# A change to a kernel

A Trainium2 kernel in raw Bass. Each change is traced through the code before it is run; then its result is given, and at the end why.

## The inputs

From the reference program:

~~~python
D_MODEL = 1024
BATCH = 1
SEQ = 256
DEPTH = 2
HEAD_DIM = 64
ROPE_THETA = 10000.0
NORM_EPS = 1e-6
Q_BLOCK = 128
D_FF = 2816
A_HEADS = 4
IDX_HEADS = 4
IDX_DIM = 64
DSA_TOPK_MAX = 256
B_HEADS = 4
MOBA_BLOCK = 256
MOBA_TOPK = 3
C_HEADS = 8
C_GROUPS = 2
C_REP = C_HEADS // C_GROUPS
CMP_BLOCK = 32
CMP_STRIDE = 16
CMP_HIDDEN = 128
SLC_BLOCK = 64
SLC_TOPN = 16
WINDOW = 512
FORCE_SCORE = 1e30
N_BRANCH = 3
A_WIDTH = A_HEADS * HEAD_DIM
B_WIDTH = B_HEADS * HEAD_DIM
C_WIDTH = C_HEADS * HEAD_DIM
IN_SIZES = (A_WIDTH, 2 * HEAD_DIM, IDX_HEADS * IDX_DIM, IDX_DIM, IDX_HEADS, 3 * B_WIDTH, C_WIDTH, 6 * C_GROUPS * HEAD_DIM, 3 * C_HEADS, N_BRANCH * D_MODEL)
IN_COLS = sum(IN_SIZES)
kernel_name = 'hybrid_dsa_moba_nsa_macaron'
_drawn_inputs = setup_inputs
def setup_inputs(seed: int = 0) -> dict:
    key = jax.random.key(seed)
    k = jax.random.split(key, 22)
    L, D = DEPTH, D_MODEL
    def nrm(kk, shape, fan_in):
        return jax.random.normal(kk, shape, jnp.float32) * (fan_in ** -0.5)
    def gain(kk, shape):
        return 1.0 + 0.05 * jax.random.normal(kk, shape, jnp.float32)
    cmp_in = CMP_BLOCK * HEAD_DIM
    return {
        'x': jax.random.normal(k[0], (BATCH, SEQ, D), jnp.float32),
        'ffn1_norm': gain(k[1], (L, D)),
        'ffn1_w_gate': nrm(k[2], (L, D, D_FF), D),
        'ffn1_w_up': nrm(k[3], (L, D, D_FF), D),
        'ffn1_w_down': nrm(k[4], (L, D_FF, D), D_FF),
        'mix_norm': gain(k[5], (L, D)),
        'w_in': nrm(k[6], (L, D, IN_COLS), D),
        'cmp_pos_k': 0.1 * jax.random.normal(k[7], (L, CMP_BLOCK, HEAD_DIM), jnp.float32),
        'cmp_w1_k': nrm(k[8], (L, cmp_in, CMP_HIDDEN), cmp_in),
        'cmp_w2_k': nrm(k[9], (L, CMP_HIDDEN, HEAD_DIM), CMP_HIDDEN),
        'cmp_pos_v': 0.1 * jax.random.normal(k[10], (L, CMP_BLOCK, HEAD_DIM), jnp.float32),
        'cmp_w1_v': nrm(k[11], (L, cmp_in, CMP_HIDDEN), cmp_in),
        'cmp_w2_v': nrm(k[12], (L, CMP_HIDDEN, HEAD_DIM), CMP_HIDDEN),
        'w_branch_a': nrm(k[13], (L, A_WIDTH, D), A_WIDTH),
        'w_branch_b': nrm(k[14], (L, B_WIDTH, D), B_WIDTH),
        'w_branch_c': nrm(k[15], (L, C_WIDTH, D), C_WIDTH),
        'w_out': nrm(k[16], (L, D, D), D),
        'ffn2_norm': gain(k[17], (L, D)),
        'ffn2_w_gate': nrm(k[18], (L, D, D_FF), D),
        'ffn2_w_up': nrm(k[19], (L, D, D_FF), D),
        'ffn2_w_down': nrm(k[20], (L, D_FF, D), D_FF),
        'final_norm': gain(k[21], (D,)),
    }
def setup_inputs(seed=0):
    import zlib
    import numpy as np
    out = dict(_drawn_inputs(seed))
    spreads = {}
    factors = {'cmp_pos_k': 8.0}
    for name, (base, spread) in spreads.items():
        noise = np.random.default_rng([zlib.crc32(name.encode()), seed]).standard_normal(out[name].shape)
        drawn = base * np.exp(spread * noise) if base else spread * noise
        out[name] = jnp.asarray(drawn.astype(out[name].dtype))
    for name, factor in factors.items():
        out[name] = (out[name] * factor).astype(out[name].dtype)
    return out
~~~

## The kernel

This version passes the check below. Parts that the changes do not touch are left out, as marked.

~~~python
from contextlib import ExitStack
import numpy as np
import concourse.bass as bass
from concourse import mybir
F32 = mybir.dt.float32
F32R = mybir.dt.float32r
BF16 = mybir.dt.bfloat16
ALU = mybir.AluOpType
ACT = mybir.ActivationFunctionType
AX_X = mybir.AxisListType.X
ds = bass.ds
P = 128
SEQ, D, DFF, DEPTH = 256, 1024, 2816, 2
NT = SEQ // P
KD = D // P
HD = 64
EPS = 1e-6
ATT_SCALE = HD ** -0.5
IDX_SCALE = (4 * HD) ** -0.5
TOPK = SEQ // 4
NCMP, CMP_STRIDE, CMP_BLOCK = 15, 16, 32
CPAD = 16
# ... lines 23 to 30 left out
SLAB = 2048
FSTEP = 256
NSTEP = DFF // FSTEP
FFN_SLABS = 3 * NSTEP
MIX_SLABS = 33
LAYER_SLABS = 2 * FFN_SLABS + MIX_SLABS
# ... lines 37 to 40 left out
NQB, NKB, NRB = 10, 8, 18
# ... lines 42 to 57 left out
ENDS = ["B", "W0", "W1", "A"]
SLOTS = [0, 1, 2, 3, 4, 5, 6, None, 7, None]
def pair_at(e):
    return SLOTS[e] if 0 <= e < len(SLOTS) else None
# ... lines 62 to 67 stand in the diff
          w_branch_a, w_branch_b, w_branch_c, w_out, ffn2_w_gate, ffn2_w_up, ffn2_w_down, final_norm,
          rows_dram, cos_t, sin_t, out):
    ctx = ExitStack()
    with ctx:
        def sb(name, shape, dt=F32):
            return ctx.enter_context(nc.sbuf_tensor(name, shape, dt))
        def sem(name):
            return ctx.enter_context(nc.semaphore(name))
        raw = sb("raw", [P, 3, SLAB])
# ... lines 77 to 79 left out
        ht_hi = sb("ht_hi", [P, KD, SEQ], F32R)
        ht_lo = sb("ht_lo", [P, KD, SEQ], F32R)
        at_hi = sb("at_hi", [P, 2, SEQ], F32R)
        at_lo = sb("at_lo", [P, 2, SEQ], F32R)
        scr = sb("scr", [P, 4 * SEQ])
# ... lines 85 to 88 left out
        gr = sb("gates", [P, NT * 3 * D])
# ... lines 90 to 99 left out
        w1 = [[v.rearrange("p (j c) -> p j c", j=8) for v in halves] for halves in
              ((w1_k[:, :], gr[:, 512:1536]),
               (prob_all[:, 1024:2048], p_t[:, 0:2, :].rearrange("p f c -> p (f c)")))]
        pc_t = w1_k[:, 0:SEQ]
        qn_t = prob[:, 1, 512:1536].rearrange("p (b c) -> p b c", b=4)
        bt_hi = sb("bt_hi", [P, 2, SEQ], F32R)
        bt_lo = sb("bt_lo", [P, 2, SEQ], F32R)
# ... lines 107 to 112 stand in the diff
        ident_b = sb("ident_b", [P, P], BF16)
        fold = sb("fold", [P, 64])
        cmask = sb("cmask", [P, NT, SEQ])
        cmask_b = sb("cmask_b", [P, NT, SEQ], BF16)
# ... lines 117 to 123 left out
        msq = sb("msq", [P, NT])
        mhalf = sb("mhalf", [P, NT])
        rstd = sb("rstd", [P, NT])
# ... lines 127 to 141 left out
        ps = ctx.enter_context(nc.psum_tensor("ps", [P, 8, 512], F32))
# ... lines 143 to 152 left out
        raw_in = [sem(f"raw_in{n}") for n in range(3)]
        hi_done = sem("hi_done")
        lo_done = sem("lo_done")
        slab_used = sem("slab_used")
        waited = sem("waited")
        x_in_sb = [sem(f"x_in{n}") for n in range(3)]
# ... lines 159 to 164 stand in the diff
        tables_in = sem("tables_in")
        setup_pe = sem("setup_pe")
        setup_v = sem("setup_v")
        setup_g = sem("setup_g")
        setup_w = sem("setup_w")
        w1_in = [sem(f"w1_in{v}") for v in range(2)]
        compressed_ps = sem("compressed_ps")
        x_new = sem("x_new")
        xt_ps = sem("xt_ps")
        hth = sem("hth")
        htl = sem("htl")
        ssq_done = sem("ssq_done")
        rstd_ready = sem("rstd_ready")
        sub_out = sem("sub_out")
# ... lines 179 to 198 left out
        o_ps = sem("o_ps")
        heads_hi = sem("heads_hi")
        ot_ps = sem("ot_ps")
        ot_h = sem("ot_h")
# ... lines 203 to 213 stand in the diff
            return of(s)[1] % 3
        def wait_raw(eng, l, s):
            i, c = of(s)
            eng.wait_ge(raw_in[c % 3], l * (32 * LAYER_SLABS // 3) + i * 32 + 32 * (c // 3 + 1))
        def wait_used(eng, l, s):
            i, c = of(s)
            eng.wait_ge(slab_used, l * LAYER_SLABS + i * 3 + (c + 1 + 3))
        def wait_hi(eng, l, s):
            i, c = of(s)
            eng.wait_ge(hi_done, l * LAYER_SLABS + i * 3 + c + 1)
        def wait_lo(eng, l, s):
            i, c = of(s)
            eng.wait_ge(lo_done, l * LAYER_SLABS + i * 3 + c + 1 + 3)
        def piece_cols(p):
            return slice(p[1] * 512, (p[1] + p[2]) * 512)
        def apart(eng):
            eng.sem_inc(waited, 1)
# ... lines 231 to 257 left out
        HID_T, K_OUT, V_OUT = slice(256, 320), slice(320, 352), slice(352, 416)
# ... lines 259 to 274 left out
        def copy_fill(copy, f):
            bank = 4 + f % 4
            if f >= len(FILLS):
                v = f - len(FILLS)
                src = ps[:, bank, :].rearrange("p (g c) -> p g c", g=2)
# ... lines 280 to 289 left out
            if k0 == k1:
                copy(q_t[:, b0:b0 + 2, :].rearrange("p b c -> p (b c)"), ps[:, bank, :], ATT_SCALE if k0 == "qs" else 1.0)
                return
            for j, (kind, b) in enumerate(FILLS[f][1:]):
                src = ps[:, bank, j * SEQ:(j + 1) * SEQ]
                if kind == "k":
                    copy(k_t[:, b, :], src, 1.0)
                else:
                    copy(q_t[:, b, :], src, ATT_SCALE if kind == "qs" else 1.0)
        def load_x(eng, n):
# ... lines 300 to 311 stand in the diff
            count = [0]
            def step(ins, name=None):
                count[0] += 1
                ins.then_inc(v_step, 1)
# ... lines 316 to 327 left out
            def convert_piece(p):
                s, c = p[0], piece_cols(p)
                if p[:2] in PIECE:
                    dve.wait_ge(first_in[PIECE[p[:2]]], 32)
                    dve.wait_ge(first_hi, PIECE[p[:2]] + 1)
                else:
                    wait_raw(dve, 0, s)
                    wait_hi(dve, 0, s)
                nc.vector.tensor_tensor(wlo[:, s, c], raw[:, s, c], whi[:, s, c].bitcast(F32), ALU.subtract)\
# ... lines 337 to 345 stand in the diff
            def residual(l, n, bank0, factor, last_slab, banks=None):
                for g in range(4):
                    if g == 2 and banks:
                        convert(l, last_slab + 2)
                        prep(l, n + 1, banks, [0])
                    half, t = g // 2, g % 2
                    if g < 3:
                        dve.wait_ge(sub_out, (l * 3 + n) * 3 + g + 1)
                    else:
                        wait_used(dve, l, last_slab)
                    xv = x[:, t, half * 512:(half + 1) * 512]
                    nc.vector.scalar_tensor_tensor(xv, ps[:, bank0 + g, :], factor, xv, ALU.mult,
                                                   ALU.add).then_inc(x_new, 1)
                if banks:
                    prep(l, n + 1, banks, [1])
            def products(l, f, i):
                r = l * 2 + f
                for t in range(NT):
# ... lines 364 to 367 left out
                    nc.vector.scalar_tensor_tensor(act[:, t, :], ps[:, bank, FSTEP:2 * FSTEP], rstd[:, t:t + 1],
                                                   sg[:, t, :], ALU.mult, ALU.mult).then_inc(act_done, 1)
            def act_rest(l, f, i):
                dve.wait_ge(ath, (l * 2 + f) * NSTEP + i + 1)
                hi, lo = act_parts(i)
                nc.vector.tensor_tensor(lo, ps[:, 2, :], hi.bitcast(F32), ALU.subtract).then_inc(atl, 1)
            def ffn(l, f):
                n, s0 = 2 * f, f * (FFN_SLABS + MIX_SLABS)
# ... lines 376 to 384 left out
                dve.wait_ge(rstd_ready, (l * 3 + n) * 3 + 3)
# ... lines 386 to 388 left out
                def one(i, end=False):
                    r, c = (0, 3 * i) if isinstance(i, int) else (i, 0)
                    convert(l, (r, s0 + c + 1))
                    convert(l, (r, s0 + c + 2))
# ... lines 393 to 395 left out
                    if not end:
                        convert(l, (r, s0 + c + 3))
                    if not isinstance(i, int):
                        act_rest(l, f, i)
# ... lines 400 to 406 stand in the diff
                dve.wait_ge(proj_done, l * 12 + 2 * u + 2)
                for c0, nh, b0, dup in ROPE[u]:
                    src = pr[:, :, c0:c0 + nh * HD].rearrange("p t (h c) -> p t h c", h=nh)
# ... lines 410 to 463 left out
            def compressed_out(l):
                dve.wait_ge(cmp_ps, l * 3 + 3)
                src = ps[:, 7, K_OUT].rearrange("p (g c) -> p g c", g=2)
# ... lines 467 to 540 left out
            def branch_out(l, br, order, pieces=range(4)):
                for g in pieces:
                    half, t = g // 2, g % 2
                    if g < 3:
                        dve.wait_ge(y_ps, l * 9 + order * 3 + g + 1)
                    else:
                        wait_used(dve, l, FFN_SLABS + (M_BR, M_BR + 2, M_BR + 3)[order])
                    dve.wait_ge(gate_ready, l * 12 + 4 * br + 2 * half + t + 1)
# ... lines 549 to 562 left out
            def mixer(l):
# ... lines 564 to 591 left out
                done = 0
# ... lines 593 to 629 left out
                branch_out(l, 0, 2, range(3, 4))
                convert(l, S + 30)
                for n in range(2, 4):
                    turned_rest(l, n)
# ... lines 634 to 641 stand in the diff
                count[0] = 0
                ffn(l, 0)
                mixer(l)
                ffn(l, 1)
# ... lines 646 to 655 stand in the diff
            def step(ins):
                n[0] += 1
                ins.then_inc(setup_g, 1)
            def own():
                pool.wait_ge(setup_g, n[0])
            step(nc.gpsimd.memset(mhalf[:, :], -0.5))
# ... lines 662 to 690 left out
            for part in x_in_sb:
                pool.wait_ge(part, 16)
            pool.sem_inc(x_new, 4)
            def norm(p):
                pool.wait_ge(ssq_done, p * NT + NT)
                apart(pool)
                nc.gpsimd.tensor_scalar(msq[:, :], ssq[:, :], 1.0 / D, EPS, ALU.mult, ALU.add).then_inc(rstd_ready, 1)
                pool.wait_ge(rstd_ready, p * 3 + 1)
                nc.gpsimd.tensor_tensor(rstd[:, :], msq[:, :], mhalf[:, :], ALU.pow).then_inc(rstd_ready, 1)
                pool.wait_ge(rstd_ready, p * 3 + 2)
                apart(pool)
                nc.gpsimd.tensor_scalar(hrstd[:, :], rstd[:, :], 0.5, None, ALU.mult).then_inc(rstd_ready, 1)
            for l in range(DEPTH):
                norm(l * 3)
                norm(l * 3 + 1)
                for w in range(6):
                    for t in range(NT):
                        pool.wait_ge(gate_t, l * 12 + 2 * w + t + 1)
                        apart(pool)
                        gv = gate[:, t, w // 2, (w % 2) * 512:(w % 2 + 1) * 512]
                        nc.gpsimd.tensor_scalar(gv, gv, 0.5, 0.5, ALU.mult, ALU.add).then_inc(gate_ready, 1)
                for g in range(4):
                    half, t = g // 2, g % 2
                    wait_step(pool, l, ("gated", 2, g))
# ... lines 715 to 737 stand in the diff
                wait_used(eng, l, (i, c - 3))
                n = slot(s)
                nc.scalar.activation(whi[:, n, 0:w], raw[:, n, 0:w], ACT.Copy).then_inc(hi_done, 1)
            def convert_piece(p):
                s, c = p[0], piece_cols(p)
                if p[:2] in PIECE:
                    eng.wait_ge(first_in[PIECE[p[:2]]], 32)
                else:
                    wait_raw(eng, 0, s)
                nc.scalar.activation(whi[:, s, c], raw[:, s, c], ACT.Copy)\
                    .then_inc(first_hi if p[:2] in PIECE else hi_done, 1)
            def squares(p):
                for t in range(NT):
                    nc.scalar.activation(p_t[:, t, :].bitcast(BF16), x[:, t, :], ACT.Square,
# ... lines 752 to 759 stand in the diff
                    squares(l * 3 + n)
            def silu(l, f, i, first):
                r, s0 = l * 2 + f, f * (FFN_SLABS + MIX_SLABS)
                wait_used(eng, l, s0 + 1 if first else s0 + 3 * i if isinstance(i, int) else (i, s0))
                for t in range(NT):
                    if not first:
                        eng.wait_ge(act_done, r * (2 * NSTEP) + i * 2 + t - 1)
                    nc.scalar.activation(sg[:, t, :], ps[:, t + (first_bank(f) if first else 0), 0:FSTEP], ACT.Silu,
                                         scale=rstd[:, t:t + 1]).then_inc(silu_done, 1)
            def act_round(l, f, i):
                eng.wait_ge(at_ps, (l * 2 + f) * NSTEP + i + 1)
                nc.scalar.activation(act_parts(i)[0], ps[:, 2, :], ACT.Copy).then_inc(ath, 1)
            def ffn(l, f):
                n, s0 = 2 * f, f * (FFN_SLABS + MIX_SLABS)
# ... lines 774 to 787 left out
                eng.wait_ge(rstd_ready, (l * 3 + n) * 3 + 3)
# ... lines 789 to 804 left out
            def project_out(l, u):
                w = 512 if u < 5 else LASTU
                wait_used(eng, l, FFN_SLABS + (2 * u + 1 if u < 5 else 12))
                for t in range(NT):
                    nc.scalar.activation(pr[:, t, u * 512:u * 512 + w], ps[:, 2 * (u % 2) + t, 0:w], ACT.Copy,
                                         scale=rstd[:, t:t + 1]).then_inc(proj_done, 1)
            def gates(l, w):
                wait_used(eng, l, FFN_SLABS + 14 + 2 * w)
                for t in range(NT):
                    nc.scalar.activation(gate[:, t, w // 2, (w % 2) * 512:(w % 2 + 1) * 512], ps[:, t, :], ACT.Tanh,
                                         scale=hrstd[:, t:t + 1]).then_inc(gate_t, 1)
            def exps(l, e, before=None):
                pair, b = PAIRS[e], e % 2
                if pair == "I":
                    eng.wait_ge(sc_ps, l * len(PAIRS) + e + 1)
                    for t in range(NT):
                        o = prob_view(b, t).rearrange("p (j e) c -> p j e c", e=2)
                        ins = nc.scalar.activation(o, score_views(t), ACT.Relu, scale=IDX_SCALE)
                    ins.then_inc(exp_done, 1)
# ... lines 824 to 831 left out
                for t in range(NT):
# ... lines 833 to 836 left out
                    for h in range(4):
                        ins = nc.scalar.activation(prob_view(b, t)[:, h, :], score_head(t, h), ACT.Exp,
                                                   bias=nmax[:, b, 4 * t + h:4 * t + h + 1],
                                                   accum_out=den[:, b, 4 * t + h:4 * t + h + 1])
                    ins.then_inc(exp_half, 1)
            def prob_out(l, e, f):
                eng.wait_ge(pt_ps, l * PT_LAYER + fills_before(e) + f + 1)
                if PAIRS[e] == "C":
                    nc.scalar.activation(pc_t, ps[:, pt_bank(e, f), 0:SEQ], ACT.Copy).then_inc(pt_a, 1)
# ... lines 846 to 848 left out
                nc.scalar.activation(p_t[:, f, :], ps[:, pt_bank(e, f), :], ACT.Copy).then_inc(pt_a, 1)
            def heads_out(l, n):
                eng.wait_ge(o_ps, l * 6 + products_to(PAIRS.index(ENDS[n])))
                if n >= 2:
                    wait_used(eng, l, FFN_SLABS + 24)
                hi = heads_parts(n)[0]
                nc.scalar.activation(hi[:, :, :].rearrange("p j c -> p (j c)"), ps[:, heads_bank(n), :],
                                     ACT.Copy).then_inc(heads_hi, 1)
            def turned(l, n):
                k, bank = 2 * n, 4 + n
                eng.wait_ge(ot_ps, l * 4 + n + 1)
                nc.scalar.activation(ht_hi[:, k:k + 2, :].rearrange("p k c -> p (k c)"), ps[:, bank, :],
                                     ACT.Copy).then_inc(ot_h, 1)
            def mixer(l):
# ... lines 863 to 865 left out
                for m in range(2, 14):
                    convert(l, S + m, last_width.get(S + m, SLAB))
                    if m == 3:
                        eng.wait_ge(rstd_ready, (l * 3 + 1) * 3 + 3)
# ... lines 870 to 872 left out
                for f in range(0, NFILL, 2):
                    if f == T1 + 1:
                        convert(l, S + 14)
                        eng.wait_ge(proj_done, l * 12 + 12)
                        nc.scalar.activation(cgt[:, :, :], pr[:, :, C_G:C_G + 24], ACT.Tanh,
                                             scale=0.5).then_inc(cg_done, 1)
# ... lines 879 to 887 left out
                nc.scalar.activation(hid3[:, :], hid2[:, :], ACT.Tanh, scale=0.7978845608028654).then_inc(gelu_t, 1)
# ... lines 889 to 917 left out
            def warm_up():
                nc.scalar.activation(warm[:, :], mhalf[:, 0:1], ACT.Silu).then_inc(warmed, 1)
            copied = []
            eng.wait_ge(setup_g, SETUP_WARM)
            warm_up()
            for l in range(DEPTH):
# ... lines 924 to 935 stand in the diff
                nc.tensor.matmul(o, xh, wh, start=start, stop=False)
                nc.tensor.matmul(o, xh, wl, start=False, stop=False)
                return nc.tensor.matmul(o, xl, wh, start=False, stop=stop)
# ... lines 939 to 941 left out
            def prep(l, n, banks, blocks=range(4)):
                for b in blocks:
                    if l == n == 0:
                        pe.wait_ge(x_in_sb[min(b, 2)], 16)
                    else:
                        pe.wait_ge(x_new, (l * 3 + n) * 4 + 2 * (b // 2) + 2)
                    if b >= 2:
# ... lines 949 to 956 stand in the diff
                    ready(l, s)
                wv = whi[:, slot(s), 0:nk * width].rearrange("p (k c) -> p k c", k=nk)
                wr = wlo[:, slot(s), 0:nk * width].rearrange("p (k c) -> p k c", k=nk)
                for kk in range(nk):
                    k = k0 + kk
                    if halfway and kk == at:
                        halfway()
                    if pieces and (s, kk) in PIECE:
                        pe.wait_ge(first_hi, PIECE[s, kk] + 1)
                        pe.wait_ge(first_lo, PIECE[s, kk] + 1)
                    elif pieces and kk == 2:
                        ready(l, s)
                    if first:
                        pe.wait_ge(htl, (l * 3 + n) * KD + k + 1)
                    for t in range(NT):
                        ins = three(ps[:, banks[t], 0:width], ht_hi[:, k, t * P:(t + 1) * P],
# ... lines 973 to 983 stand in the diff
                    for j in range(2):
                        ins = three(ps[:, bank0 + bank_of(g), :], hi[:, k0 + j, t * P:(t + 1) * P],
                                    lo[:, k0 + j, t * P:(t + 1) * P], wv[:, j, half * 512:(half + 1) * 512],
                                    wr[:, j, half * 512:(half + 1) * 512], start and j == 0, stop and j == 1)
                    if g == 3:
                        ins.then_inc(slab_used, 1)
                    elif signal is not None:
                        ins.then_inc(signal, 1)
            def gate_up(l, f, i, first=False, halfway=None):
                r, s0 = l * 2 + f, f * (FFN_SLABS + MIX_SLABS)
                if not first:
                    pe.wait_ge(act_done, r * (2 * NSTEP) + i * 2)
                for a in range(2):
# ... lines 997 to 999 left out
                    wide(l, s, 4 * a, 4, (b, b + 1), 512, 0, KD - 1, first, 2 * f,
                         halfway if a == 0 else None, 3 if head else 2, head)
            def turn(l, f, i):
                r = l * 2 + f
                pe.wait_ge(act_done, r * (2 * NSTEP) + i * 2 + 2)
                for j in range(2):
                    for t in range(NT):
# ... lines 1007 to 1016 stand in the diff
                s0, last = f * (FFN_SLABS + MIX_SLABS), NSTEP - 1
                banks = (2, 3) if f == 0 else (4, 5)
                if f == l == 0:
                    prep(l, 0, banks, [0, 1])
                gate_up(l, f, 0, True, lambda: prep(l, 2 * f, banks, [2, 3]))
                wide(l, s0 + 2, 0, 4, (0, 1), 512, 0, KD - 1, pieces=l == f == 0)
                turn(l, f, 0)
                wide(l, s0 + 3, 4, 4, (0, 1), 512, 0, KD - 1)
                down(l, f, 0, s0 + 4, start=True)
                turn(l, f, 1)
                with pe.Fori(2, last) as i:
                    gate_up(l, f, i)
                    down(l, f, i - 1, (i, s0 + 1))
                    turn(l, f, i)
                gate_up(l, f, last)
                down(l, f, last - 1, s0 + 3 * last + 1, between={2: lambda: turn(l, f, last)})
                if not ends(l, f):
                    n = 2 * f + 1
# ... lines 1035 to 1041 stand in the diff
                    if f % 2:
                        wait_step(pe, l, ("fill", f - 4))
                    else:
                        pe.wait_ge(fill_a, l * 7 + (f - 4) // 2 + 1)
                for j in range(2):
                    for t in range(NT):
                        cols_out = slice(j * SEQ + t * P, j * SEQ + (t + 1) * P)
                        if f < len(FILLS):
                            b = FILLS[f][0][j]
                            src = rs[:, t, b, :] if b < NRB else \
                                pr[:, t, C_Q + (b - NRB) * P:C_Q + (b - NRB + 1) * P]
                            ins = nc.tensor.transpose(ps[:, bank, cols_out], src, ident[:, :])
                        else:
                            c0 = (C_KC if f == len(FILLS) else C_VC) + j * HD
                            for p0 in (0, HD):
                                ins = nc.tensor.matmul(ps[p0:p0 + HD, bank, cols_out], pr[:, t, c0:c0 + HD],
                                                       ident[:, :], start=True, stop=True)
                ins.then_inc(fill_ps, 1)
            def compress(l):
                for v in range(2):
                    pe.wait_ge(w1_in[v], (l + 1) * 32)
                for j in range(8):
                    for half in range(2):
                        for v in range(2):
                            r0 = 2 * CPAD * (2 * half + v)
                            ins = nc.tensor.matmul(ps[r0:r0 + 2 * CPAD, 7, 0:P], cmpm[:, v, 8 * half + j, :],
                                                   w1[v][half][:, j, :], start=j == 0, stop=j == 7,
                                                   skip_group_check=True)
                ins.then_inc(compressed_ps, 1)
            def scores(l, e):
# ... lines 1072 to 1079 left out
                if pair == "C":
                    for t in range(NT):
# ... lines 1082 to 1084 left out
                        for j in range(4):
                            ins = nc.tensor.matmul(ps[:, 4, t * P + 32 * j:t * P + 32 * j + 32],
# ... lines 1087 to 1089 left out
                    ins.then_inc(sc_ps, 1)
                    return
                for t, bank in ((0, 4), (1, 2), (1, 3)):
                    nk = (t + 1) * P
# ... lines 1094 to 1102 left out
                for n, (h, t) in enumerate(SCORE_ORDER):
                    nk = (t + 1) * P
                    row = slice(64 * (h % 2), 64 * (h % 2) + 64)
# ... lines 1106 to 1108 left out
                    ins = nc.tensor.matmul(score_head(t, h), q_t[row, qb + h // 2, t * P:(t + 1) * P],
                                           k_t[row, kb + kstep * (h // 2), 0:nk], start=opens, stop=n >= 6,
                                           skip_group_check=True)
                    if (h, t) == (3, 0):
                        ins.then_inc(odd_done, 1)
                ins.then_inc(sc_ps, 1)
            def turn_probs(l, e, f):
                pair, b = PAIRS[e], e % 2
                wait_step(pe, l, ("scaled", e, PT_FILLS[f][0]))
                if pair == "C":
                    for t in range(NT):
                        ins = nc.tensor.transpose(ps[:, 5, t * P:(t + 1) * P], prob[:, b, t * P:(t + 1) * P],
                                                  ident[:, :])
                    ins.then_inc(pt_ps, 1)
# ... lines 1123 to 1129 left out
                ins.then_inc(pt_ps, 1)
            def weighted(l, e):
# ... lines 1132 to 1155 left out
                ins.then_inc(o_ps, 1)
            def turn_z(l, *pieces):
                for n in pieces:
                    wait_step(pe, l, ("z", 1 if n < 2 else 3))
                    for j in range(2):
                        for t in range(NT):
                            k = 2 * n + j
                            ins = nc.tensor.transpose(ps[:, 4 + n, j * SEQ + t * P:j * SEQ + (t + 1) * P],
                                                      gate[:, t, 0, k * P:(k + 1) * P], ident[:, :])
                    ins.then_inc(ot_ps, 1)
            def mixer(l):
                S = FFN_SLABS
                for u in range(5):
                    banks = (2 * (u % 2), 2 * (u % 2) + 1)
# ... lines 1170 to 1221 left out
                tall(l, S + 25, at_hi, at_lo, 0, 0, True, True, y_ps,
                     {2: lambda: pe.wait_ge(gate_t, l * 12 + 12)}, bank_of=y_bank)
# ... lines 1224 to 1228 left out
                for a in range(4):
# ... lines 1230 to 1232 left out
                    if a == 0:
                        tall(l, S + 29, ht_hi, ht_lo, 0, 0, True, False, None,
                             {3: lambda: wait_step(pe, l, ("gated", 0, 3))})
                    elif a < 3:
                        tall(l, S + 29 + a, ht_hi, ht_lo, 2 * a, 0, False, False)
                    else:
                        tall(l, S + 32, ht_hi, ht_lo, 6, 0, False, True, sub_out,
# ... lines 1240 to 1251 stand in the diff
            idle_matmuls(2)
            for l in range(DEPTH):
                ffn(l, 0)
                mixer(l)
                ffn(l, 1)
        @block.sync
        def _(sp):
            def load(l, s, parts):
                i, c = of(s)
                before = c - 3
                sp.wait_ge(lo_done, l * LAYER_SLABS + i * 3 + before + 1 + 3)
                for dst, src in parts:
                    sp.dma_start(dst, src).then_inc(raw_in[slot(s)], 16)
            def rows_cols(w, l, r0, nk, c0, n):
                v = w[ds(l, 1), ds(r0, nk * P), ds(c0, n)]
                return v.rearrange("a (k p) c -> p (a k) c", p=P)
            def slab(s, nk):
                return lambda w: raw[:, slot(s), 0:nk * w].rearrange("p (k c) -> p k c", k=nk)
            def load_gate_up(l, s, wg, wu, a, col):
                v = slab(s, 4)(512)
# ... lines 1272 to 1286 stand in the diff
                load(l, s, [(v[:, 0:h, :], rows_cols(w, l, r0, h, c0, n)),
                            (v[:, h:nk, :], rows_cols(w, l, r0 + h * P, nk - h, c0, n))])
            def ffn(l, f, wg, wu, wd):
                s0 = f * (FFN_SLABS + MIX_SLABS)
                i0 = 1
                if l == f == 0:
                    load_first()
                    load_gate_up(l, s0 + 3, wg, wu, 1, FSTEP)
                    load_halves(l, s0 + 4, wd, 0, 2, 0, D)
                    i0 = 2
                else:
                    for a in range(2):
                        load_gate_up(l, s0 + a, wg, wu, a, 0)
                with sp.Fori(i0, NSTEP) as i:
                    for a in range(2):
                        load_gate_up(l, (i, s0 - 1 + a), wg, wu, a, i * FSTEP)
                    load_halves(l, (i, s0 + 1), wd, i * FSTEP - FSTEP, 2, 0, D)
                if l == f == 0:
# ... lines 1305 to 1310 stand in the diff
                    load_halves(l, S + m, w_in, 512 * (m % 2), 4, 512 * (m // 2), 512)
                sp.wait_ge(ssq_done, (l * 3 + 1) * NT + NT)
                sp.wait_ge(slab_used, l * LAYER_SLABS + FFN_SLABS + 3)
                for v, a, w in ((0, 0, cmp_w1_k), (1, 0, cmp_w1_v), (1, 1, cmp_w1_v)):
                    sp.dma_start(w1[v][a], rows_cols(w, l, 8 * a * P, 8, 0, P)).then_inc(w1_in[v], 16)
                for m, k0, nk in M_LAST:
                    load_halves(l, S + m, w_in, k0 * P, nk, 5 * 512, LASTU)
                for m in (13, 14):
                    load_halves(l, S + m, w_in, 512 * (m - 13), 4, M_G, 512)
                for q in range(2, 12):
                    if q == 5:
                        sp.wait_ge(fill_ps, (l + 1) * NFILL)
                        sp.dma_start(w1[0][1], rows_cols(cmp_w1_k, l, 8 * P, 8, 0, P)).then_inc(w1_in[0], 16)
                    load_halves(l, S + 13 + q, w_in, 512 * (q % 2), 4, M_G + 512 * (q // 2), 512)
                for m, w, r0 in ((25, w_branch_b, 0), (26, w_branch_c, 0), (27, w_branch_c, 256),
                                 (28, w_branch_a, 0), (29, w_out, 0), (30, w_out, 256), (31, w_out, 512),
                                 (32, w_out, 768)):
                    load_halves(l, S + m, w, r0, 2, 0, D)
            for l in range(DEPTH):
# ... lines 1330 to 1342 stand in the diff
def rope_tables():
    half = HD // 2
    inv = np.float32(10000.0) ** (-np.arange(half, dtype=np.float32) / np.float32(half))
    ang = np.arange(SEQ, dtype=np.float32)[:, None] * inv[None, :].astype(np.float32)
# ... lines 1347 to 1363 left out
~~~

## The check

Each version is built for the chip and then run in the instruction-level simulator with its race detector on. The run must end, and the outputs must be finite and agree with the reference within bounds. A version can fail by a data race, a semaphore race, a deadlock, NaN or inf, wrong values, a read of memory that it has not written, or a refusal by the build. The simulator fills memory that was never written with NaN and refuses most reads of bytes that still belong to an earlier tile. The race detector takes semaphore waits and drains, with what follows from them, as order. Queue order serves between TensorE's matmuls and transposes, except in the row-tile case below; on another engine it does not order a compute instruction's write after an earlier compute instruction's read, whatever the distance. It also counts as data races, when nothing orders them, two engines on one PSUM bank and 32-partition quadrant, reads included; two matmuls from different row tiles of one tiling mode into one bank and quadrant; and two Pool instructions in which different Q7 cores both read or both write the same 16 partitions, the cores being counted from each operand's start partition. A wait on an engine's compute instruction covers its earlier compute instructions. Most reads of SBUF or PSUM bytes last written under another tensor's name are refused, padding included.

## Change 1, to the kernel above

~~~diff
--- before.py
+++ after.py
@@ -62,6 +62,7 @@
 FIRST = [(0, 0, 1), (0, 1, 1), (0, 2, 2), (1, 0, 1), (1, 1, 1), (1, 2, 2), (2, 0, 2), (2, 2, 2)]
 PIECE = {p[:2]: n for n, p in enumerate([p for p in FIRST if p[1] + p[2] < 4])}
 X_PARTS = ((0, 256), (256, 256), (512, 512))
+LAST_ORDER = [0, 2, 1, 3]
 V_STEPS = 220
 SETUP_WARM, SETUP_G = 1, 18
 def build(nc, x_in, ffn1_w_gate, ffn1_w_up, ffn1_w_down, w_in, cmp_w1_k, cmp_w2_k, cmp_w1_v, cmp_w2_v,
@@ -107,6 +108,7 @@
         cos_s = sb("cos_s", [P, NT, HD])
         sin_s = sb("sin_s", [P, NT, HD])
         rtmp = prob[:, 0, 0:NT * 8 * HD].rearrange("p (t h c) -> p t h c", t=NT, h=8)
+        xg = gr[:, D:3 * D].rearrange("p (m c) -> p m c", m=4)
         last_ms = sb("last_ms", [P, 2 * NT])
         warm = sb("warm", [P, 1])
         ident = sb("ident", [P, P])
@@ -159,6 +161,7 @@
         zeros_in = sem("zeros_in")
         first_in = [sem(f"first_in{n}") for n in range(len(FIRST) - 3)]
         first_hi = sem("first_hi")
+        head_ps = sem("head_ps")
         first_lo = sem("first_lo")
         warmed = sem("warmed")
         rows_in = sem("rows_in")
@@ -203,11 +206,21 @@
         y_ps = sem("y_ps")
         zsum = sem("zsum")
         out_done = sem("out_done")
+        last_msq = sem("last_msq")
+        last_rstd = sem("last_rstd")
+        xg_done = sem("xg_done")
+        scaled_out = [sem(f"scaled_out{m}") for m in range(4)]
         at_step = {}
         def ends(l, f):
             return l == DEPTH - 1 and f == 1
         def first_bank(f):
             return 6 if f else 4
+        def head_block(l, n, b):
+            return l == n == 0 and b < 2
+        def turned_x(l, n, k, banks):
+            if head_block(l, n, k // 2):
+                return ps[:, (2, 3, 6, 1)[k], 0:SEQ]
+            return ps[:, banks[(k // 2) % 2], (k % 2) * SEQ:(k % 2 + 1) * SEQ]
         def of(s):
             return s if isinstance(s, tuple) else (0, s)
         def slot(s):
@@ -300,12 +313,23 @@
             c0, w = X_PARTS[n]
             eng.dma_start(x[:, :, c0:c0 + w], x_in[:, :, c0:c0 + w].rearrange("a (t p) d -> p (a t) d", p=P))\
                 .then_inc(x_in_sb[n], 16)
+        def load_piece(eng, p):
+            s, r0, nk = p
+            v = raw[:, s, piece_cols(p)].rearrange("p (k c) -> p k c", k=nk)
+            row, col = 512 * (s % 2) + r0 * P, FSTEP * (s // 2)
+            done = first_in[PIECE[p[:2]]] if p[:2] in PIECE else raw_in[s]
+            for j, w in enumerate((ffn1_w_gate, ffn1_w_up)):
+                part = w[ds(0, 1), ds(row, nk * P), ds(col, FSTEP)].rearrange("a (k p) c -> p (a k) c", p=P)
+                eng.dma_start(v[:, :, j * FSTEP:(j + 1) * FSTEP], part).then_inc(done, 16)
         def table_loads():
             for n, w in enumerate((cmp_w2_k, cmp_w2_k, cmp_w2_v)):
                 yield w2_all[:, :, n, :], w.rearrange("l p d -> p l d")
             yield cos_s[:, :, :], cos_t.rearrange("(t p) c -> p t c", p=P)
             yield sin_s[:, :, :], sin_t.rearrange("(t p) c -> p t c", p=P)
         TABLE_DMAS = 5
+        def out_part(m):
+            half, t = LAST_ORDER[m] // 2, LAST_ORDER[m] % 2
+            return out[0, t * P:(t + 1) * P, half * 512:half * 512 + 512]
         block = ctx.enter_context(nc.Block())
         @block.vector
         def _(dve):
@@ -337,9 +361,11 @@
                     .then_inc(first_lo if p[:2] in PIECE else lo_done, 1)
             def prep(l, n, banks, blocks=range(4)):
                 for k in [2 * b + j for b in blocks for j in range(2)]:
-                    if k % 2 == 0:
+                    if head_block(l, n, k // 2):
+                        dve.wait_ge(hth, k + 1)
+                    elif k % 2 == 0:
                         dve.wait_ge(hth, (l * 3 + n) * KD + k + 2)
-                    src = ps[:, banks[(k // 2) % 2], (k % 2) * SEQ:(k % 2 + 1) * SEQ]
+                    src = turned_x(l, n, k, banks)
                     nc.vector.scalar_tensor_tensor(ht_lo[:, k, :], src, gain(l, n, k),
                                                    ht_hi[:, k, :].bitcast(F32), ALU.mult,
                                                    ALU.subtract).then_inc(htl, 1)
@@ -400,7 +426,8 @@
                 with dve.Fori(1, NSTEP - 1) as i:
                     one(i)
                 one(NSTEP - 1, ends(l, f))
-                residual(l, n, 4, 0.5, s0 + FFN_SLABS - 1, (2, 3) if not ends(l, f) else None)
+                if not ends(l, f):
+                    residual(l, n, 4, 0.5, s0 + FFN_SLABS - 1, (2, 3))
             def rope(l, u):
                 if u == 0:
                     dve.wait_ge(tables_in, TABLE_DMAS * 16)
@@ -634,8 +661,13 @@
                 for m in range(31, 34):
                     convert(l, S + m)
                 residual(l, 1, 0, 1.0, S + 32, (4, 5))
+            def mean_square(t):
+                dve.wait_ge(ssq_done, 3 * DEPTH * NT + 2 * t + 2)
+                nc.vector.scalar_tensor_tensor(msq[:, t:t + 1], last_ms[:, 2 * t:2 * t + 1], EPS,
+                                               last_ms[:, 2 * t + 1:2 * t + 2], ALU.add, ALU.add)\
+                    .then_inc(last_msq, 1)
             dve.sem_inc(lo_done, 3)
-            nc.vector.memset(scr[:, 0:512], 0.0).then_inc(zeros_in, 1)
+            nc.vector.memset(scr[:, 0:256], 0.0).then_inc(zeros_in, 1)
             dve.wait_ge(setup_pe, 1)
             nc.vector.tensor_copy(cols[:, :], ps[:, 0, 0:112]).then_inc(setup_v, 1)
             for l in range(DEPTH):
@@ -646,10 +678,36 @@
                 assert count[0] == V_STEPS, count[0]
             gf = gr[:, 0:D]
             dve.wait_ge(setup_w, 16)
-            for t in range(NT):
-                dve.wait_ge(rstd_ready, 3 * DEPTH * 3 + 3 + 2 * t)
-                nc.vector.scalar_tensor_tensor(x[:, t, :], x[:, t, :], rstd[:, t:t + 1], gf, ALU.mult,
-                                               ALU.mult).then_inc(x_new, 1)
+            n_last = ((DEPTH - 1) * 3 + 2) * 3
+            def cols_of(m):
+                half = LAST_ORDER[m] // 2
+                return slice(half * 512, half * 512 + 512)
+            def last_residual(m):
+                if m < 3:
+                    dve.wait_ge(sub_out, n_last + m + 1)
+                else:
+                    wait_used(dve, DEPTH - 1, LAYER_SLABS - 1)
+                xv = x[:, LAST_ORDER[m] % 2, cols_of(m)]
+                nc.vector.scalar_tensor_tensor(xv, ps[:, 4 + LAST_ORDER[m], :], 0.5, xv, ALU.mult, ALU.add)\
+                    .then_inc(x_new, 1)
+            def weigh(m):
+                dve.wait_ge(x_new, 3 * DEPTH * 4 + m + 1)
+                nc.vector.tensor_tensor(xg[:, m, :], x[:, LAST_ORDER[m] % 2, cols_of(m)], gf[:, cols_of(m)],
+                                        ALU.mult).then_inc(xg_done, 1)
+            last_residual(0)
+            weigh(0)
+            last_residual(1)
+            weigh(1)
+            mean_square(0)
+            last_residual(2)
+            dve.wait_ge(last_rstd, 1)
+            nc.vector.tensor_scalar(xg[:, 0, :], xg[:, 0, :], rstd[:, 0:1], None, ALU.mult).then_inc(scaled_out[0], 1)
+            last_residual(3)
+            weigh(2)
+            mean_square(1)
+            dve.wait_ge(last_rstd, 2)
+            nc.vector.scalar_tensor_tensor(xg[:, 3, :], x[:, 1, 512:D], rstd[:, 1:2], gf[:, 512:D], ALU.mult,
+                                           ALU.mult).then_inc(scaled_out[3], 1)
         @block.gpsimd
         def _(pool):
             n = [0]
@@ -715,23 +773,15 @@
                     a, b = (gate[:, t, br, half * 512:(half + 1) * 512] for br in (1, 2))
                     nc.gpsimd.tensor_tensor(a, a, b, ALU.add).then_inc(zsum, 1)
                 norm(l * 3 + 2)
-            p = 3 * DEPTH
-            pool.wait_ge(ssq_done, p * NT + 2)
-            apart(pool)
-            nc.gpsimd.tensor_scalar(msq[:, :], last_ms[:, 0:2], EPS, None, ALU.add).then_inc(rstd_ready, 1)
             for t in range(NT):
-                pool.wait_ge(ssq_done, p * NT + 3 + t)
-                pool.wait_ge(rstd_ready, p * 3 + 1 + 2 * t)
-                c = slice(t, t + 1)
-                nc.gpsimd.tensor_tensor(msq[:, c], msq[:, c], last_ms[:, 2 + t:3 + t], ALU.add)\
-                    .then_inc(rstd_ready, 1)
-                pool.wait_ge(rstd_ready, p * 3 + 2 + 2 * t)
-                nc.gpsimd.tensor_tensor(rstd[:, c], msq[:, c], mhalf[:, c], ALU.pow).then_inc(rstd_ready, 1)
+                pool.wait_ge(last_msq, t + 1)
+                nc.gpsimd.tensor_tensor(rstd[:, t:t + 1], msq[:, t:t + 1], mhalf[:, t:t + 1], ALU.pow)\
+                    .then_inc(last_rstd, 1)
         @block.scalar
         def _(eng):
-            load_x(eng, 0)
             eng.dma_start(rows[:, :], rows_dram).then_inc(rows_in, 16)
             load_x(eng, 1)
+            load_piece(eng, FIRST[1])
             def convert(l, s, w=SLAB):
                 wait_raw(eng, l, s)
                 i, c = of(s)
@@ -752,8 +802,11 @@
                                          accum_out=ssq[:, t:t + 1]).then_inc(ssq_done, 1)
             def prep(l, n, banks, blocks=range(4)):
                 for k in [2 * b + j for b in blocks for j in range(2)]:
-                    eng.wait_ge(xt_ps, (l * 3 + n) * 4 + k // 2 + 1)
-                    src = ps[:, banks[(k // 2) % 2], (k % 2) * SEQ:(k % 2 + 1) * SEQ]
+                    if head_block(l, n, k // 2) and k % 2 == 0:
+                        eng.wait_ge(head_ps, k // 2 + 1)
+                    else:
+                        eng.wait_ge(xt_ps, (l * 3 + n) * 4 + k // 2 + 1)
+                    src = turned_x(l, n, k, banks)
                     nc.scalar.activation(ht_hi[:, k, :], src, ACT.Copy,
                                          scale=gain(l, n, k)).then_inc(hth, 1)
                 if 3 in blocks and not l == n == 0:
@@ -924,12 +977,20 @@
                 ffn(l, 0)
                 mixer(l)
                 ffn(l, 1)
-            for g in range(4):
+            for m, g in enumerate(LAST_ORDER):
                 half, t = g // 2, g % 2
-                eng.wait_ge(x_new, 3 * DEPTH * 4 + g + 1)
+                eng.wait_ge(x_new, 3 * DEPTH * 4 + m + 1)
                 nc.scalar.activation(p_t[:, t, half * 256:(half + 1) * 256].bitcast(BF16),
                                      x[:, t, half * 512:(half + 1) * 512], ACT.Square, scale=D ** -0.5,
-                                     accum_out=last_ms[:, g:g + 1]).then_inc(ssq_done, 1)
+                                     accum_out=last_ms[:, m:m + 1]).then_inc(ssq_done, 1)
+            for m in (1, 2):
+                t = LAST_ORDER[m] % 2
+                eng.wait_ge(last_rstd, t + 1)
+                eng.wait_ge(xg_done, m + 1)
+                nc.scalar.activation(xg[:, m, :], xg[:, m, :], ACT.Copy, scale=rstd[:, t:t + 1])\
+                    .then_inc(scaled_out[m], 1)
+            eng.wait_ge(scaled_out[2], 1)
+            eng.dma_start(out_part(2), xg[:, 2, :]).then_inc(out_done, 16)
         @block.tensor
         def _(pe):
             def three(o, xh, xl, wh, wl, start, stop):
@@ -949,8 +1010,10 @@
                         pe.wait_ge(htl, (l * 3 + n) * KD + 2 * (b - 1))
                     for j in range(2):
                         for t in range(NT):
-                            ins = nc.tensor.transpose(ps[:, banks[b % 2], j * SEQ + t * P:j * SEQ + (t + 1) * P],
+                            ins = nc.tensor.transpose(turned_x(l, n, 2 * b + j, banks)[:, t * P:(t + 1) * P],
                                                       x[:, t, (2 * b + j) * P:(2 * b + j + 1) * P], ident[:, :])
+                        if j == 0 and head_block(l, n, b):
+                            ins.then_inc(head_ps, 1)
                     ins.then_inc(xt_ps, 1)
             def wide(l, s, k0, nk, banks, width, kstart, kstop, first=False, n=0, halfway=None, at=2, pieces=False):
                 if not pieces:
@@ -973,11 +1036,12 @@
                                     ht_lo[:, k, t * P:(t + 1) * P], wv[:, kk, :], wr[:, kk, :],
                                     k == kstart, k == kstop)
                 ins.then_inc(slab_used, 1)
-            def tall(l, s, hi, lo, k0, bank0, start, stop, signal=None, between={}, bank_of=lambda g: g):
+            def tall(l, s, hi, lo, k0, bank0, start, stop, signal=None, between={}, bank_of=lambda g: g,
+                     order=range(4)):
                 ready(l, s)
                 wv = whi[:, slot(s), :].rearrange("p (j c) -> p j c", j=2)
                 wr = wlo[:, slot(s), :].rearrange("p (j c) -> p j c", j=2)
-                for g in range(4):
+                for g in order:
                     half, t = g // 2, g % 2
                     if g in between:
                         between[g]()
@@ -1007,10 +1071,10 @@
                         ins = nc.tensor.transpose(ps[:, 2, j * SEQ + t * P:j * SEQ + (t + 1) * P],
                                                   act[:, t, j * P:(j + 1) * P], ident[:, :])
                 ins.then_inc(at_ps, 1)
-            def down(l, f, i, s, start=False, between={}):
+            def down(l, f, i, s, start=False, between={}, order=range(4)):
                 pe.wait_ge(atl, (l * 2 + f) * NSTEP + i + 1)
                 if isinstance(i, int) and i == NSTEP - 1:
-                    tall(l, s, ht_hi, ht_lo, KD - 2, 4, False, True, sub_out, between)
+                    tall(l, s, ht_hi, ht_lo, KD - 2, 4, False, True, sub_out, between, order=order)
                 else:
                     tall(l, s, at_hi, at_lo, 0, 4, start, False, None, between)
             def ffn(l, f):
@@ -1035,7 +1099,7 @@
                     down(l, f, last, s0 + FFN_SLABS - 1, between={3: lambda: prep(l, n, (2, 3), [0])})
                     prep(l, n, (2, 3), [1])
                 else:
-                    down(l, f, last, s0 + FFN_SLABS - 1)
+                    down(l, f, last, s0 + FFN_SLABS - 1, order=LAST_ORDER)
             def fill(l, f):
                 bank = 4 + f % 4
                 if f >= 4:
@@ -1240,12 +1304,12 @@
                              {3: lambda: prep(l, 2, (4, 5), [0])})
                 prep(l, 2, (4, 5), [1])
             def idle_matmuls(n):
-                z = scr[:, 0:512].bitcast(BF16)
+                z = scr[:, 0:256].bitcast(BF16)
                 for _ in range(n):
                     nc.tensor.matmul(ps[:, 7, :], z[:, 0:P], z[:, 0:512], start=True, stop=True)
             pe.sem_inc(slab_used, 3)
             pe.wait_ge(zeros_in, 1)
-            idle_matmuls(6)
+            idle_matmuls(4)
             pe.wait_ge(rows_in, 16)
             pe.wait_ge(setup_g, 5)
             nc.tensor.transpose(ps[:, 0, 0:112], rows[:, :], ident[0:112, 0:112]).then_inc(setup_pe, 1)
@@ -1272,15 +1336,12 @@
                 load(l, s, [(v[:, :, 0:FSTEP], rows_cols(wg, l, 512 * a, 4, col, FSTEP)),
                             (v[:, :, FSTEP:], rows_cols(wu, l, 512 * a, 4, col, FSTEP))])
             def load_first():
+                load_x(sp, 0)
                 for p in FIRST:
-                    s, r0, nk = p
                     if p == (1, 0, 1):
                         load_x(sp, 2)
-                    v = slab(s, 4)(512)[:, r0:r0 + nk, :]
-                    row, col = 512 * (s % 2) + r0 * P, FSTEP * (s // 2)
-                    done = first_in[PIECE[p[:2]]] if p[:2] in PIECE else raw_in[s]
-                    sp.dma_start(v[:, :, 0:FSTEP], rows_cols(ffn1_w_gate, 0, row, nk, col, FSTEP)).then_inc(done, 16)
-                    sp.dma_start(v[:, :, FSTEP:], rows_cols(ffn1_w_up, 0, row, nk, col, FSTEP)).then_inc(done, 16)
+                    if p != FIRST[1]:
+                        load_piece(sp, p)
             def load_halves(l, s, w, r0, nk, c0, n):
                 v = slab(s, nk)(n)
                 h = nk // 2
@@ -1305,6 +1366,10 @@
                     for dst, src in table_loads():
                         sp.dma_start(dst, src).then_inc(tables_in, 16)
                 load_halves(l, s0 + FFN_SLABS - 1, wd, DFF - FSTEP, 2, 0, D)
+                if ends(l, f):
+                    sp.wait_ge(x_new, (l * 3 + 2) * 4 + 4)
+                    sp.dma_start(gr[:, 0:D], final_norm.rearrange("(a d) -> a d", a=1).broadcast_to([P, D]))\
+                        .then_inc(setup_w, 16)
             def mixer(l):
                 S = FFN_SLABS
                 for m in range(10):
@@ -1330,13 +1395,10 @@
                 ffn(l, 0, ffn1_w_gate, ffn1_w_up, ffn1_w_down)
                 mixer(l)
                 ffn(l, 1, ffn2_w_gate, ffn2_w_up, ffn2_w_down)
-            sp.wait_ge(x_new, 3 * DEPTH * 4 + 1)
-            sp.dma_start(gr[:, 0:D], final_norm.rearrange("(a d) -> a d", a=1).broadcast_to([P, D]))\
-                .then_inc(setup_w, 16)
-            for t in range(NT):
-                sp.wait_ge(x_new, 3 * DEPTH * 4 + 4 + t + 1)
-                sp.dma_start(out[0, t * P:(t + 1) * P, :], x[:, t, :]).then_inc(out_done, 16)
-            sp.wait_ge(out_done, NT * 16)
+            for m in (0, 1, 3):
+                sp.wait_ge(scaled_out[m], 1)
+                sp.dma_start(out_part(m), xg[:, m, :]).then_inc(out_done, 16)
+            sp.wait_ge(out_done, 4 * 16)
 _INS = ["x", "ffn1_w_gate", "ffn1_w_up", "ffn1_w_down", "w_in", "cmp_w1_k", "cmp_w2_k", "cmp_w1_v", "cmp_w2_v",
         "w_branch_a", "w_branch_b", "w_branch_c", "w_out", "ffn2_w_gate", "ffn2_w_up", "ffn2_w_down", "final_norm"]
 _ROWS = ["ffn1_norm", "mix_norm", "ffn2_norm", "cmp_pos_k", "cmp_pos_v"]
~~~

### Trace

1. Hunks in order.
 - `LAST_ORDER = [0, 2, 1, 3]`: a constant.
 - `xg`: view of `gr[:, D:3*D]`, 4 x 512.
 - Semaphores `head_ps`, `last_msq`, `last_rstd`, `xg_done`, `scaled_out[4]`.
 - `head_block`, `turned_x`: k=0..3 of the first prep go to PSUM banks 2, 3, 6, 1.
 - `load_piece`, `out_part`: helpers.
 - DVE `prep`: new waits on `hth`; source from `turned_x`.
 - DVE `ffn`: no residual when `ends`.
 - `mean_square`; zero memset of `scr` cut to 256 columns.
 - DVE tail: residual, weigh, mean, scale.
 - Pool tail: only the two pows.
 - ACT head: x part 0 dropped, `FIRST[1]` loaded; ACT `prep` waits on `head_ps`.
 - ACT tail: squares in `LAST_ORDER`, scaling of xg 1 and 2, one output DMA.
 - PE: `prep` target and `head_ps`; `order` in `tall` and `down`; idle matmuls 6 to 4.
 - SP: x part 0, pieces, earlier final_norm load, three output DMAs.

2. First loads. Does `load_piece` address the old bytes? For p=(0,1,1), `piece_cols` is 512:1024 of `raw[:,0]`, row 128, col 0; the old slab view `[:, 1:2, :]` is the same. `PIECE` holds the five pieces with sum below 4, matching `first_in` of length 5; the other three still signal `raw_in[s]`. Piece 1 is skipped on SP by `if p != FIRST[1]` and issued once on ACT, giving `first_in[1]` its 32. x part 0 now comes from SP once, with 16 on `x_in_sb[0]`. Closed.

3. Head transposes. For b=0, PE writes bank 2 (k=0), then `head_ps` becomes 1, then bank 3 (k=1) and `xt_ps` 1. For b=1 it writes bank 6, `head_ps` 2, then bank 1, `xt_ps` 2. ACT waits `head_ps` 1, `xt_ps` 1, `head_ps` 2, `xt_ps` 2. DVE waits `hth >= k+1`: 1, 2, 3, 4. So DVE reads bank k only after ACT has finished it, while ACT is in another bank. The Trainium skill's PSUM page says any two engines on one bank and quadrant collide, and no pair of that kind appears here.

4. Do later writers meet those banks too early? Block 2 rewrites bank 2 after `htl >= 2`, so k=0 was read by both. Block 3 rewrites bank 3 after `htl >= 4`, past k=1. For k=4 and 5 in bank 2, DVE waits `hth >= 6`, after both ACT reads. Bank 1 is next written by `wide(l, s0 + 2, ..., (0, 1))`, which follows `gate_up` with its `htl >= k+1` waits through 8. Bank 6 is next written by `down(l, f, 0, ...)`, later still on PE. The printed idle matmuls use bank 7 and the setup transpose bank 0. No collision.

5. Warm-up. `z = scr[:, 0:256].bitcast(BF16)` has 512 bf16 columns, and `z[:, 0:512]` lies within the memset. Whether another reader wants zeros in scr 256:512 rests on left-out lines; the memset signals only `zeros_in`, whose printed waiter is PE's warm-up. Fewer idle matmuls change only timing.

6. Final `down` order. In `tall`, g goes 0, 2, 1, 3: the first three signal `sub_out`, and g=3 signals `slab_used`, still last. Residuals before this one number five, so `sub_out` stands at 15 and `n_last` = (3+2)*3 = 15. `last_residual(0..2)` wait 16, 17, 18 and read banks 4, 6, 5, those just completed; m=3 reads 7 after `wait_used` of LAYER_SLABS-1, the same slab as s0 + FFN_SLABS - 1. PE is in another bank each time.

7. final_norm load. `sp.wait_ge(x_new, 24)`: Pool's 4 plus five residuals of 4 give 24 when the mixer residual of layer 1 has ended. Old contents of `gr[:, 0:D]` include gate branch 0 and a w1 piece. Is any reader alive? The residual's last piece waited on PE's `slab_used` after `turn_z`, and a wait on an engine's compute instruction covers its earlier compute instructions; DVE's own gate writes precede too, through the PE transposes that wait on "z". Pool's `gate_ready` and `zsum` work is upstream of the branch sums. Whether the FFN keeps `act` or `sg` inside `gr` stands in left-out lines; this is not assumed. Can the wait deadlock? No last-residual increment is needed for 24, so DVE's `setup_w` wait is met. The old threshold of 25 would have locked with DVE's wait, but it is gone.

8. DVE tail, same-engine hazards. `weigh(m)` waits `x_new` 24+m+1: 25 and 26 for m=0, 1, and 27 for m=2, each after its own residual. Columns: m=0 is t=0 low, m=1 t=0 high, m=2 t=1 low. xg slots do not overlap `gf` at `gr[:, 0:D]`.
 - Does scaling xg 0 race with `weigh(0)`? No `xg_done` wait is there. But `last_rstd >= 1` comes from Pool after `last_msq >= 1`, from `mean_square(0)`, issued after `weigh(0)`; that wait covers it.
 - xg 3 reads x t=1 high, written by `last_residual(3)`. `last_rstd >= 2` passes through `mean_square(1)`, issued later. Covered likewise.

9. Statistics. ACT's loop runs g=0, 2, 1, 3 and writes `last_ms` columns 0..3, so columns 0, 1 belong to t=0 and 2, 3 to t=1. `mean_square(t)` reads 2t and 2t+1 after `ssq_done` 12+2t+2, that is 14 and 16. Square with scale D^-0.5 sums to the mean; EPS is added once. Pool takes the power -0.5. Values agree.
 - WAR on `msq`: DVE passed `rstd_ready` 18 after Pool's norm reads.
 - WAR on `rstd`: Pool's write follows `last_msq`, hence DVE's products, and ACT's silu reads through `ssq_done`; Pool's own hrstd read through `rstd_ready` 18 on DVE. Closed.
 - The removed Pool block contained the only `rstd_ready` increments past 18, and its only printed waiter was the removed DVE loop.

10. Scaling and output. ACT m=1 waits `last_rstd` 1 and `xg_done` 2; m=2 waits `last_rstd` 2 and `xg_done` 3. `weigh` runs 0, 1, 2, so the counts mean those slots. Copy with a [P,1] scale is legal for ScalarE, whose affine takes per-partition operands according to the Trainium skill's ScalarE page. SP sends m=0, 1, 3 and ACT m=2, each after its own `scaled_out`. Rows and halves from `out_part` match the slots. `out_done` reaches 4*16 and is waited on only at its full total, so no partial fill matters. The DMAs read xg, which nothing rewrites.

11. Operand legality. `scalar_tensor_tensor` on `last_ms` and `xg` has both SBUF inputs starting at partition 0, so the quadrant hang does not arise. The residual takes one tensor from PSUM. Pool touches only SBUF. The in-place fp32 `tensor_scalar` has identical input and output, no shifted overlap. No SBUF is added, and xg stays under the tensor "gates".

12. Weighing. No fault follows from the printed lines. The riskiest new access is the early DMA into `gr[:, 0:D]` during the last FFN, closed for gate readers by `sp.wait_ge(x_new, (l * 3 + 2) * 4 + 4)`; what remains is a possible hidden view of `gr` used in the FFN. Next is the unguarded-looking scaling of xg 0, closed by `dve.wait_ge(last_rstd, 1)`. The forecast is a pass.

Verdict before the run: it passes the check (chance of passing: 83 in 100).

### Result

The version passed the check. It also gave the right result on a Trainium2 chip.

## Why change 1 passed

A near version failed with a data race:

~~~text
PsumBankConflict: PSUM bank conflict (core 0): DVE READ(ps) and the earlier Activation READ(ps) both use PSUM bank 2, partitions 0-31, and nothing orders them: the earlier instruction is Activation instruction #8 and engine DVE is only synchronized with Activation instructions through #7.
Prior Instruction I-1941 : ACT Activation wait:S[xt_ps]>=1 out=[dt.float32r@ht_hi_set+256:[[2048, 128], [1, 256]]] in=[dt.float32@ps_set+1280:[[4096, 128], [1, 256]], 0, dt.float32@cols_set+1:[[112, 128], [1, 1]], 0] func=ActivationFunctionType.Copy  update:S[hth]++1
[cut]
~~~

From that version to this one:

~~~diff
--- before.py
+++ after.py
@@ -162,4 +162,5 @@
         first_in = [sem(f"first_in{n}") for n in range(len(FIRST) - 3)]
         first_hi = sem("first_hi")
+        head_ps = sem("head_ps")
         first_lo = sem("first_lo")
         warmed = sem("warmed")
@@ -215,4 +216,10 @@
         def first_bank(f):
             return 6 if f else 4
+        def head_block(l, n, b):
+            return l == n == 0 and b < 2
+        def turned_x(l, n, k, banks):
+            if head_block(l, n, k // 2):
+                return ps[:, (2, 3, 6, 1)[k], 0:SEQ]
+            return ps[:, banks[(k // 2) % 2], (k % 2) * SEQ:(k % 2 + 1) * SEQ]
         def of(s):
             return s if isinstance(s, tuple) else (0, s)
@@ -355,6 +362,9 @@
             def prep(l, n, banks, blocks=range(4)):
                 for k in [2 * b + j for b in blocks for j in range(2)]:
-                    dve.wait_ge(hth, (l * 3 + n) * KD + k + 1)
-                    src = ps[:, banks[(k // 2) % 2], (k % 2) * SEQ:(k % 2 + 1) * SEQ]
+                    if head_block(l, n, k // 2):
+                        dve.wait_ge(hth, k + 1)
+                    elif k % 2 == 0:
+                        dve.wait_ge(hth, (l * 3 + n) * KD + k + 2)
+                    src = turned_x(l, n, k, banks)
                     nc.vector.scalar_tensor_tensor(ht_lo[:, k, :], src, gain(l, n, k),
                                                    ht_hi[:, k, :].bitcast(F32), ALU.mult,
@@ -793,6 +803,9 @@
             def prep(l, n, banks, blocks=range(4)):
                 for k in [2 * b + j for b in blocks for j in range(2)]:
-                    eng.wait_ge(xt_ps, (l * 3 + n) * 4 + k // 2 + 1)
-                    src = ps[:, banks[(k // 2) % 2], (k % 2) * SEQ:(k % 2 + 1) * SEQ]
+                    if head_block(l, n, k // 2) and k % 2 == 0:
+                        eng.wait_ge(head_ps, k // 2 + 1)
+                    else:
+                        eng.wait_ge(xt_ps, (l * 3 + n) * 4 + k // 2 + 1)
+                    src = turned_x(l, n, k, banks)
                     nc.scalar.activation(ht_hi[:, k, :], src, ACT.Copy,
                                          scale=gain(l, n, k)).then_inc(hth, 1)
@@ -998,6 +1011,8 @@
                     for j in range(2):
                         for t in range(NT):
-                            ins = nc.tensor.transpose(ps[:, banks[b % 2], j * SEQ + t * P:j * SEQ + (t + 1) * P],
+                            ins = nc.tensor.transpose(turned_x(l, n, 2 * b + j, banks)[:, t * P:(t + 1) * P],
                                                       x[:, t, (2 * b + j) * P:(2 * b + j + 1) * P], ident[:, :])
+                        if j == 0 and head_block(l, n, b):
+                            ins.then_inc(head_ps, 1)
                     ins.then_inc(xt_ps, 1)
             def wide(l, s, k0, nk, banks, width, kstart, kstop, first=False, n=0, halfway=None, at=2, pieces=False):
~~~

The deciding rule is in the message and the Trainium skill's PSUM page: ScalarE and VectorE must not be in one bank and quadrant together, even when both only read.

In the near version DVE waited `hth, (l * 3 + n) * KD + k + 1`, and k=0 and k=1 shared a bank. The printed ACT read starts at element 1280 = 2*512 + 256, and its output at `ht_hi` + 256, so it is k=1 in the upper half of bank 2. It is Activation #8, and DVE was ordered only through #7, which is likely k=0. The DVE line is cut; the pair is likely DVE's k=0 read against ACT's k=1 read.

The passing version removes the overlap in two ways. For k=0 to 3 at l=n=0, `turned_x` gives banks `(2, 3, 6, 1)[k]`, so `dve.wait_ge(hth, k + 1)` suffices: ACT moves on to another bank. From k=4, and in every other prep, two k still share a bank, and `elif k % 2 == 0` waits `k + 2`, until ACT has read both. The kernel before the change used that wait for every even k. `head_ps` lets ACT start on the first half before `xt_ps`.

The near version's chip run is not shown; the skill page measures such read pairs as an error and mostly wrong data.

The trace in hindsight. Step 3 decided it: one bank per k, and DVE behind ACT on each. Step 4 closed the shared pair k=4 and 5 with `hth >= 6`; the same line gives `hth >= 8` for k=6 and 7, which the step did not name.

Step 9 is false in "its only printed waiter was the removed DVE loop": the removed Pool block also waited on `rstd_ready`, at 19 and 21 and at 20 and 22. Those waits went with the block, so nothing is left waiting.

Steps 5 and 7 left doubts on left-out lines: other readers of `scr`, and FFN views of `gr`. The pass settles them for the simulator, and the correct chip result shows no harm in that run.

Step 12 ranked the `gr` load first and did not name the loosened `hth` wait, which the near version shows to be a real risk without the bank split.

To carry over. When a wait between two PSUM readers is loosened from a pair of blocks to a single block, check that the other engine's next access is in a different bank, since two reads on one bank and quadrant also collide.
